# A change to a kernel

A Trainium2 kernel in Tile. Each change is traced through the code before it is run; then its result is given, and at the end why.

## The inputs

From the reference program:

~~~python
D_MODEL = 1024
BATCH = 1
SEQ = 1024
DEPTH = 1
CHUNK = 64
Q_BLOCK = 128
HEAD_DIM = 64
FOX_HEADS = 8
DSA_HEADS = 8
IDX_HEADS = 8
IDX_DIM = 32
TOPK_MAX = 256
ROPE_THETA = 500000.0
ROPE_FRACTION = 4
D_FF = 2816
N_SUBLAYERS = 3
NORM_EPS = 1e-6
FOX_WIDTH = FOX_HEADS * HEAD_DIM
DSA_WIDTH = DSA_HEADS * HEAD_DIM
IN_SIZES = (FOX_WIDTH, FOX_WIDTH, FOX_WIDTH, FOX_HEADS, DSA_WIDTH, HEAD_DIM, HEAD_DIM, IDX_HEADS * IDX_DIM, IDX_DIM, IDX_HEADS, D_MODEL, D_MODEL)
D_IN = sum(IN_SIZES)
kernel_name = 'hybrid_fox_dsa_macaron_block'
_drawn_inputs = setup_inputs
def setup_inputs(seed: int = 0) -> dict:
    key = jax.random.key(seed)
    ks = jax.random.split(key, 24)
    L = DEPTH
    def nrm(k, shape, fan_in, gain=1.0):
        return jax.random.normal(k, shape, jnp.float32) * (gain * fan_in ** -0.5)
    x = jax.random.normal(ks[0], (BATCH, SEQ, D_MODEL), jnp.float32)
    c = jax.random.normal(ks[1], (BATCH, D_MODEL), jnp.float32)
    offsets = jax.random.randint(ks[2], (BATCH, 1), 0, 1024) * CHUNK
    positions = (offsets + jnp.arange(SEQ, dtype=jnp.int32)[None, :]).astype(jnp.int32)
    ada_w = nrm(ks[3], (L, D_MODEL, 3 * N_SUBLAYERS * D_MODEL), D_MODEL, 0.5)
    ada_b = 0.02 * jax.random.normal(ks[4], (L, 3 * N_SUBLAYERS * D_MODEL), jnp.float32)
    norm_g = 1.0 + 0.05 * jax.random.normal(ks[5], (L, N_SUBLAYERS, D_MODEL), jnp.float32)
    ffn1_w1 = nrm(ks[6], (L, D_MODEL, D_FF), D_MODEL)
    ffn1_w3 = nrm(ks[7], (L, D_MODEL, D_FF), D_MODEL)
    ffn1_w2 = nrm(ks[8], (L, D_FF, D_MODEL), D_FF)
    w_in = nrm(ks[9], (L, D_MODEL, D_IN), D_MODEL)
    fox_f_bias = 2.0 + 0.1 * jax.random.normal(ks[10], (L, FOX_HEADS), jnp.float32)
    fox_qk_g = 1.0 + 0.05 * jax.random.normal(ks[11], (L, 2, HEAD_DIM), jnp.float32)
    dsa_qk_g = 1.0 + 0.05 * jax.random.normal(ks[12], (L, 2, HEAD_DIM), jnp.float32)
    w_br_fox = nrm(ks[13], (L, FOX_WIDTH, D_MODEL), FOX_WIDTH)
    w_br_dsa = nrm(ks[14], (L, DSA_WIDTH, D_MODEL), DSA_WIDTH)
    w_out = nrm(ks[15], (L, D_MODEL, D_MODEL), D_MODEL)
    ffn2_w1 = nrm(ks[16], (L, D_MODEL, D_FF), D_MODEL)
    ffn2_w3 = nrm(ks[17], (L, D_MODEL, D_FF), D_MODEL)
    ffn2_w2 = nrm(ks[18], (L, D_FF, D_MODEL), D_FF)
    return {'x': x, 'c': c, 'positions': positions, 'ada_w': ada_w, 'ada_b': ada_b,
            'norm_g': norm_g, 'ffn1_w1': ffn1_w1, 'ffn1_w3': ffn1_w3, 'ffn1_w2': ffn1_w2,
            'w_in': w_in, 'fox_f_bias': fox_f_bias, 'fox_qk_g': fox_qk_g, 'dsa_qk_g': dsa_qk_g,
            'w_br_fox': w_br_fox, 'w_br_dsa': w_br_dsa, 'w_out': w_out,
            'ffn2_w1': ffn2_w1, 'ffn2_w3': ffn2_w3, 'ffn2_w2': ffn2_w2}
def setup_inputs(seed=0):
    import zlib
    import numpy as np
    out = dict(_drawn_inputs(seed))
    spreads = {}
    factors = {'ada_b': 3.705, 'norm_g': 4.454, 'fox_f_bias': 64.0, 'fox_qk_g': 8.0, 'dsa_qk_g': 8.0}
    for name, (base, spread) in spreads.items():
        noise = np.random.default_rng([zlib.crc32(name.encode()), seed]).standard_normal(out[name].shape)
        drawn = base * np.exp(spread * noise) if base else spread * noise
        out[name] = jnp.asarray(drawn.astype(out[name].dtype))
    for name, factor in factors.items():
        out[name] = (out[name] * factor).astype(out[name].dtype)
    return out
~~~

## The kernel

This version passes the check below. Parts that the changes do not touch are left out, as marked.

~~~python
from bisect import insort
from contextlib import ExitStack
from copy import copy
from itertools import islice
from random import Random
import re
import numpy as np
import concourse.bass as bass
import concourse.tile as tile
from concourse import mybir
F32 = mybir.dt.float32
F32R = mybir.dt.float32r
BF16 = mybir.dt.bfloat16
F16 = mybir.dt.float16
# ... lines 15 to 20 left out
PSUM = bass.MemoryType.PSUM
DRAM = bass.MemoryType.DRAM
D = 1024
T = 1024
FF = 2816
NF = FF // 128
H = 512
# ... lines 28 to 35 left out
WIDTH = {BF16: 2, U16: 2, F16: 2}
def rearranged(shape, pattern, **sizes):
    left, right = ([g.strip("()").split() for g in re.findall(r"\([^)]*\)|\S+", side)] for side in pattern.split("->"))
    sizes = dict(sizes)
# ... lines 40 to 45 left out
class View:
# ... lines 47 to 55 left out
    def shape(self):
        shape, dt = list(self.tile.full), self.tile.dt
        for name, a, kw in self.ops:
# ... lines 59 to 69 left out
            elif name == "to_broadcast":
                shape = list(a[0])
            elif name == "rearrange":
                shape = rearranged(shape, *a, **kw)
            elif name == "bitcast":
                shape = shape[:-1] + [shape[-1] * WIDTH.get(dt, 4) // WIDTH.get(a[0], 4)]
                dt = a[0]
        return shape
    def region(self):
# ... lines 79 to 82 left out
        for j, n in zip(i if isinstance(i, tuple) else (i,), self.tile.full):
# ... lines 84 to 86 left out
            elif isinstance(j, int):
# ... lines 88 to 93 left out
        for name, a, kw in self.ops:
            t = t[a[0]] if name == "__getitem__" else getattr(t, name)(*a, **kw)
        return t
class LateTile(View):
    def __init__(self, pool, shape, dt, kw):
        self.tile, self.ops = self, ()
        self.pool, self.full, self.dt, self.kw, self.t = pool, list(shape), dt, kw, None
        self.key = (id(pool), kw.get("tag") or id(self))
        self.uses, self.log, self.slot, self.first = 0, [], None, None
    def real(self):
        if self.t is None:
            kw = self.kw
            if self.pool.own and kw.get("tag"):
                if self.slot is None:
                    free = self.pool.plan.slots(self)
# ... lines 109 to 115 stand in the diff
    def __init__(self, plan, p, space, own):
        self.plan, self.p, self.space, self.own = plan, p, space, own
    def reserve(self, shape, dt, tag, n):
        for i in range(n):
            self.p.tile(list(shape), dt, tag=f"{tag}{i}", name=tag, bufs=1)
    def tile(self, shape, dt, **kw):
        t = LateTile(self, shape, dt, kw)
        if not self.plan.on:
            t.real()
        return t
class Task:
    def __init__(self, i, engine, op, a, kw):
        self.i, self.engine, self.op, self.a, self.kw = i, engine, op, a, kw
        self.after, self.left, self.ready, self.new, self.placed = [], 0, 0.0, [], False
# ... lines 130 to 137 left out
class Plan:
    ENGINES = ("tensor", "vector", "scalar", "gpsimd", "sync")
    def __init__(self, tc):
        self.tc, self.on, self.tasks, self.behind, self.inorder = tc, False, [], 0, False
# ... lines 142 to 151 left out
    def together(self, took, *calls):
        if not self.on:
            for c in calls:
                self.issue("tensor", *c)
            return
        self.take("tensor", "together", calls[0][1], {}, calls, took)
    def take(self, engine, op, a, kw, calls=None, took=0.0):
# ... lines 159 to 161 left out
        t.rank, t.fixed = t.i + self.behind, self.inorder and engine == "sync"
        t.calls, t.took = calls or ((op, a, kw),), took
        self.tasks.append(t)
        writes, reads = [], []
        for _, b, w in t.calls:
            writes += [v for v in (b[0], w.get("accum_out")) if isinstance(v, View)]
            reads += [v for v in list(b[1:]) + [x for n, x in w.items() if n != "accum_out"] if isinstance(v, View)]
        before = set()
        for views, write in ((reads, False), (writes, True)):
            for v in views:
                r = v.region()
                for r2, j, w2 in v.tile.log:
                    if (write or w2) and j != t.i and all(p < q2 and p2 < q for (p, q), (p2, q2) in zip(r, r2)):
# ... lines 175 to 180 left out
        t.ready = max([getattr(v.tile, "written", 0.0) for v in reads] + [0.0])
        tiles = {id(v.tile): v.tile for v in reads + writes + self.wanted}
        self.wanted = []
        for x in tiles.values():
            if x.t is None and x.first is None:
                t.new.append(x)
                x.first = t.i
            elif x.t is None:
                before.add(x.first)
            x.uses += 1
        t.stored = op == "dma_start" and isinstance(a[0], View) and a[0].tile.pool.space == DRAM
        t.tiles = list(tiles.values())
        t.written = [v.tile for v in writes]
# ... lines 194 to 199 left out
        t.n, t.rows = int(np.prod(shape[1:])), shape[0]
# ... lines 201 to 209 left out
        elif engine == "vector":
            if op in ("tensor_scalar", "tensor_copy", "reciprocal"):
# ... lines 212 to 216 left out
        if engine == "tensor" and not took:
            m = a[2] if op == "matmul" else a[1]
            w = a[1].shape
            t.cols = int(np.prod(w[1:])) if a[1].tile.dt not in (BF16, F16) else 64
            t.exact = m.tile.dt in (F32R, BF16, F16) or any(o[0] == "bitcast" and F32R in o[1] for o in m.ops)
# ... lines 222 to 226 left out
    def close(self):
        self.on = False
        for x in self.kept.values():
            if x.slot is not None:
                self.slots(x).append((x.end, x.slot))
        self.kept = {}
    def slots(self, x):
        return self.done.setdefault(x.key, [(0.0, i) for i in range(x.kw.get("bufs", 1))])
    def length(self, t, e):
# ... lines 236 to 240 left out
        if e == "tensor":
            if t.took:
                return t.took, 0.23
            if t.exact:
                d = max(0.04, 0.003 + n / 2286.0)
                if t.cols == 128 and n < 256 and t.rows > 1:
                    d = 0.11
            elif t.op == "transpose":
                d = n / 1174.0
            else:
                d = max(0.224, 0.009 + n / (595.0 if t.rows > 1 else 1200.0))
            return d, 0.23
        more = "accum_out" in t.kw
        if e == "scalar":
            ap = sum(isinstance(t.kw.get(x), View) for x in ("bias", "scale"))
            start = 0.07 if isinstance(t.a[1], View) and t.a[1].tile.pool.space == PSUM else 0.11
            return start + n / 1200.0 + (0.14 if more else 0.0) + (0.06 if ap else 0.0), 0.16
        if e == "gpsimd":
            if t.op in ("tensor_scalar", "memset"):
                return 0.24 + n / 1190.0, 0.105
            return 0.06 + n / 440.0, 0.105
        if t.op == "tensor_tensor_scan":
            d = 0.15 + n / 480.0
        elif t.op == "tensor_tensor_reduce":
# ... lines 265 to 270 stand in the diff
            d = 0.07 + n / 960.0
        return max(0.2, d), 0.145
    def deadlines(self, slack):
        tasks = self.tasks
        at = 0.0
        ordered = sorted(tasks, key=lambda t: t.rank)
        for t in ordered:
# ... lines 278 to 280 left out
            t.due = at + slack
            if t.engine == "tensor":
                t.due = at
                at += t.len
# ... lines 285 to 291 left out
        for n, t in enumerate(ordered):
# ... lines 293 to 295 left out
        for t in ordered:
            for x in t.new:
                if not x.kw.get("tag"):
                    continue
                q = frees.setdefault(x.key, [])
                n = count.get(x.key, 0)
                if n < x.kw["bufs"]:
                    count[x.key] = n + 1
                elif q:
# ... lines 305 to 307 left out
            for i in ends.get(t.pos, ()):
                if i in born and id(born[i]) not in self.kept and born[i].kw.get("tag"):
                    frees.setdefault(born[i].key, []).append(i)
        for t in reversed(ordered):
# ... lines 312 to 314 left out
            for u in soft.get(t.pos, ()):
                d = min(d, u.due - t.len - t.lat)
            t.due = t.i - 1e5 if t.fixed else d
    def place(self, tie, noise, strict, spare, wide):
# ... lines 319 to 321 left out
        free, port, wire = dict(self.free), dict(self.port), self.wire
        done = {s: sorted(v) for s, v in self.done.items()}
        tiles = {id(x): x for t in tasks for x in t.tiles}
        uses, ends, writ, slots = ({i: f(x) for i, x in tiles.items()} for f in (
            lambda x: x.uses, lambda x: getattr(x, "end", 0.0), lambda x: getattr(x, "written", 0.0), lambda x: x.slot))
        waiting = {e: [] for e in self.ENGINES}
# ... lines 328 to 336 left out
        todo = sorted(range(len(tasks)), key=lambda i: tasks[i].rank)
        at, window = 0, self.window * wide // 200
        def room(t):
            when = 0.0
            if t.rank > low + window:
                return None
            for s, n, bufs in t.need:
                first = news[s][0] == t.i
                if not first and bufs <= max(strict, 1):
                    return None
                got = done[s]
                if len(got) < n + (0 if first else min(spare, bufs // 4)):
# ... lines 349 to 352 left out
        while len(order) < len(tasks):
            best = None
            while placed[todo[at]]:
                at += 1
            low = tasks[todo[at]].rank
# ... lines 358 to 398 left out
            for x in t.written:
# ... lines 400 to 417 left out
    def flush(self, keep=()):
# ... lines 419 to 422 left out
        for t in tasks:
            t.tagged = [x for x in t.new if x.kw.get("tag")]
# ... lines 425 to 439 left out
        end, order, self.free, self.port, self.wire, self.done, uses, ends, writ, slots = best
        for x in {id(x): x for t in tasks for x in t.tiles}.values():
            n = id(x)
            x.uses, x.end, x.written, x.slot = uses[n], ends[n], writ[n], slots[n]
# ... lines 444 to 446 left out
        with self.tc.manual_schedule():
            for s, _, t, e, _ in self.trace:
                for c in t.calls:
# ... lines 450 to 477 left out
def rsqrt(k, y, v, pool, tag, bufs=2):
# ... lines 479 to 482 left out
    for _ in range(3):
# ... lines 484 to 516 left out
def norm_apply(k, s, hf, x, rb, cs=range(8)):
# ... lines 518 to 552 left out
        self.parts = [room([128, D], f"d_{name}{x}") for x in "hl"]
# ... lines 554 to 638 left out
    hf, o = tk // 4, (tk % 4) * 128
# ... lines 640 to 652 left out
def rope_tables(k, pos_i, room, inv_t):
# ... lines 654 to 656 left out
    ang, kk, low, a2 = (room[:, i * n:i * n + n].rearrange("p (a b) -> p a b", a=8) for i in range(4))
# ... lines 658 to 687 left out
def rope(k, x, nh, cs, half, tmp, eng, tks=slice(0, 8)):
# ... lines 689 to 720 left out
def small_parts(k, p, tmp, ps_t):
# ... lines 722 to 753 left out
    for hf in range(2):
        pt = ps_t(F32)
# ... lines 756 to 762 left out
def index_scores(k, p, tmp, ps_t, ps2):
# ... lines 764 to 775 left out
    for hf in range(2):
        pt = ps_t(F32R)
        for b in range(4):
            nc.tensor.transpose(pt[:, b * 128:b * 128 + 128], iks[:, hf * 4 + b, :], k.ident_r)
        nc.vector.tensor_copy(ikt[:, hf * H:hf * H + H], pt.bitcast(F32))
    for h0 in (0, 2, 4, 6):
# ... lines 782 to 787 left out
        for h in range(h0, h0 + 2):
            iqt = p.tile([128, 768], F32R, tag="iqt", name="iqt", bufs=2)
            for c0, n in ((0, 4), (4, 2)):
                pt = ps_t(F32R)
                for b in range(n):
                    nc.tensor.transpose(pt[:, b * 128:b * 128 + 128], iqs[:, c0 + b, h - h0, :], k.ident_r)
                nc.scalar.activation(iqt[:, c0 * 128:(c0 + n) * 128], pt[:, :n * 128].bitcast(F32), AF.Copy)
            for qb in range(2, 8):
# ... lines 796 to 801 left out
                r = tmp.tile([128, T], F32, tag="ir", name="ir", bufs=2)
# ... lines 803 to 812 left out
def topk(k, tmp):
# ... lines 814 to 841 left out
    def halves(qb):
# ... lines 843 to 846 left out
        a = tmp.tile([128, T], U16, tag="tka", name="tka", bufs=1)[:, :n]
# ... lines 848 to 850 left out
    def signs(x, c):
        for qb in (7, 6, 5):
            j = tmp.tile([128, T], BF16, tag="tka", name="tks", bufs=1)[:, :(qb + 1) * 128]
# ... lines 854 to 863 left out
    def both():
# ... lines 865 to 871 left out
        for qb in (7, 6, 5):
            e = tmp.tile([128, T], U16, tag="tke", name="tke", bufs=1)[:, :(qb + 1) * 128]
# ... lines 874 to 887 left out
    for i, _ in enumerate(rounds()):
# ... lines 889 to 891 left out
    for _ in b:
        yield
def masks(k, tmp):
    nc = k.nc
    for qb in range(2, 8):
        w = (qb + 1) * 128
        t, s = k.thr[:, qb - 2:qb - 1], k.s[qb]
        e, y = (tmp.tile([128, T], BF16, tag="tk" + x, name="tk" + x, bufs=1)[:, :w] for x in "ey")
        g = tmp.tile([128, T], F32, tag="tkg", name="tkg", bufs=1)[:, :w]
        need = tmp.tile([128, 2], F32, tag="tkn", name="tkn", bufs=2)
        nc.vector.tensor_scalar(e, s, t, None, op0=ALU.is_gt, op1=ALU.add, accum_out=need[:, 0:1])
        nc.vector.tensor_scalar(need[:, 1:2], need[:, 0:1], -1.0, float(TOPK), op0=ALU.mult, op1=ALU.add)
        nc.vector.tensor_scalar(e, s, t, None, op0=ALU.is_equal)
        yield
        nc.vector.tensor_scalar(y, s, t, BIG, op0=ALU.is_lt, op1=ALU.mult)
        nc.vector.tensor_tensor_scan(g, e, e, 0.0, op0=ALU.add, op1=ALU.bypass)
        yield
        nc.vector.scalar_tensor_tensor(e, g, need[:, 1:2], e, op0=ALU.is_gt, op1=ALU.mult)
        k.mask[qb] = s.bitcast(BF16)[:, :w]
        nc.vector.scalar_tensor_tensor(k.mask[qb], e, BIG, y, op0=ALU.mult, op1=ALU.add)
        yield
# ... lines 913 to 938 left out
def natural_group(k, p, tmp, src, ptile, wide, normed=True, weight=2.5):
# ... lines 940 to 959 left out
def fox_group(k, p, tmp, src, i, ptile, wide=False):
# ... lines 961 to 983 left out
class Ahead:
    def __init__(self, k, parts, n):
        self.k, self.parts, self.q, self.n = k, list(parts), [], n
        self.fill(n)
    def fill(self, n):
        while self.parts and len(self.q) < n:
            src, cols, ring = self.parts.pop(0)
# ... lines 991 to 995 left out
def gates(k, ws, hf, tmp, ptile, fine=1, n=16):
    nc = k.nc
    for b in range(n):
        w = next(ws)
        tick(k)
        ps = ptile()
        for i, c in enumerate(proj_t(k, ps, w, hf)):
            if i % fine == fine - 1:
                tick(k)
                yield 0.6 if b < 2 else 1.06
        t = tmp.tile([128, H], F32, tag="gt", name="gt", bufs=2)
        nc.scalar.activation(t, ps, AF.Tanh, scale=0.5)
        st = nc.gpsimd if hf and b == n - 1 else nc.sync
        later(k, 2, lambda b=b, t=t, st=st: st.dma_start(k.d_gate[b, :, hf * H:hf * H + H], t))
        yield
    while k.tails:
        tick(k)
def last_gate(k, part, ptile):
    nc = k.nc
    w = {}
    for j in range(2):
        for n, d in enumerate(part.parts):
# ... lines 1018 to 1023 left out
    t = t512(k, name="gt")
    nc.scalar.activation(t, ps, AF.Tanh, scale=0.5)
    k.st.dma_start(k.d_gate[15, :, H:2 * H], t)
def value_scales(k, pt):
    nc = k.nc
    m, ps = k.vmax, pt(F32)
# ... lines 1030 to 1037 left out
    nc.vector.reciprocal(k.vs, ps[:, 256:258])
    nc.vector.tensor_scalar(k.vs, k.vs, 2.0 ** 14, None, op0=ALU.mult)
def v_stack(k, p, src, i):
# ... lines 1041 to 1043 left out
    for h in range(src.shape[2] // 64):
        x = src[:, :, h * 64:h * 64 + 64]
        v = p.tile([128, 8, 128], F16, tag="vst", name="vst", bufs=4)
# ... lines 1047 to 1050 left out
def turned(k, out, src, n, gain, ps_t):
    nc = k.nc
    nc.want(*out)
    rows = slice(0, n)
    for hf in range(2):
        pt = ps_t(F32)
        for b in range(4):
            nc.tensor.transpose(pt[rows, b * 128:b * 128 + 128], src(hf * 4 + b), k.ident)
        sl = slice(hf * H, hf * H + H)
        hi, lo = (t[rows, sl] for t in out)
        if gain is None:
            nc.scalar.activation(hi, pt[rows, :], AF.Copy)
            nc.vector.tensor_sub(lo, pt[rows, :], hi.bitcast(F32))
        else:
            nc.scalar.activation(hi, pt[rows, :], AF.Copy, scale=gain)
            nc.vector.scalar_tensor_tensor(lo, pt[rows, :], gain, hi.bitcast(F32), op0=ALU.mult, op1=ALU.subtract)
        if n == 64:
            for t in out:
                nc.gpsimd.tensor_scalar(t[64:128, sl], t[rows, sl].bitcast(F32), 1.0, 1.0, op0=ALU.mult, op1=ALU.mult)
        yield
def q_parts(k, src, gain, ps_t):
    k.qs = [k.ap0.tile([128, T], F32R, tag="qs", name="qs", bufs=4) for _ in range(2)]
    yield from turned(k, k.qs, src, 128, gain, ps_t)
def k_parts(k, p, src, n, gain, ps_t):
    k.ks = [p.tile([128, T], F32R, tag="kst", name="kst", bufs=4) for _ in range(2)]
    yield from turned(k, k.ks, src, n, gain, ps_t)
class Head:
    pass
def att_scores(k, p, heads, j, ps2):
# ... lines 1080 to 1086 stand in the diff
            n, m = chunks((qb + 1) * 128)
            if n == 1:
                t = ps2()
                ps[qb] = [t[:, 0:512], t[:, 512:1024]]
            else:
                ps[qb] = [ps2() for _ in heads]
            cs = slice(qb * 128, qb * 128 + 128)
            for i in range(n):
                for x, (qi, ki) in enumerate(((0, 0), (0, 1), (1, 0))):
                    for h, hd in enumerate(heads):
                        r = slice(h * 64, h * 64 + 64)
                        last = x == 2 and not (hd.diag and i == n - 1)
                        calls.append(("matmul", (ps[qb][h][:, i * 512:i * 512 + m], hd.q[qi][r, cs], hd.kk[ki][r, i * m:i * m + m]),
                                      dict(start=x == 0, stop=last)))
                    took += 0.004 + m / 2286.0
        for qb in qbs:
            n, m = chunks((qb + 1) * 128)
            e = (n - 1) * 512 + m
            for h, hd in enumerate(heads):
                if hd.diag:
# ... lines 1107 to 1132 stand in the diff
            b0 = 2 * n0 if qbs[0] % 2 else 0
            nc.sync.dma_start_transpose(hd.t[:, b0:b0 + o // 128, :], pp[:, :o])
        yield
def att_values(k, p, hds, j, ps_y):
    nc = k.nc
    py = ps_y()
    n0 = 2 * j + 1
    def part(h, low, kb):
        first = n0 * low + kb
        second = 2 * n0 + (n0 + 1) * low + kb
        out = py[0:64 if low else 128, h * 256:h * 256 + 256].rearrange("p (a b) -> p a b", a=2)
        if kb < n0:
            return out, hds[h].t[:, first:second + 1:second - first, :]
        return out[:, 1:2, :], hds[h].t[:, second:second + 1, :]
    for g in range(j + 1):
        todo = [(0, 0, 0), (0, 0, 1), (0, 1, 0), (1, 0, 0), (1, 1, 0), (1, 0, 1), (1, 1, 1), (0, 1, 1)]
        calls = []
        for low, i, h in todo:
            out, x = part(h, low, 2 * g + i)
            calls.append(("matmul", (out, hds[h].v(2 * g + i, 64 if low else 128), x),
                          dict(start=g == 0 and not calls, stop=g == j and len(calls) in (4, 7), skip_group_check=True)))
        if g == 0:
            nc.together(0.241, *calls[:2])
            calls = calls[2:]
        for _, a, kw in calls:
            nc.tensor.matmul(*a, **kw)
        yield
    c = int(not hds[0].diag)
    t = p.tile([64, H], F32, tag="yt", name="yt", bufs=2)
    nc.scalar.activation(t, py[64:128, :], AF.Copy, scale=k.vu[64:128, c:c + 1])
    nc.vector.scalar_tensor_tensor(t, py[0:64, :], k.vu[0:64, c:c + 1], t, op0=ALU.mult, op1=ALU.add)
    hds[0].st.dma_start(hds[0].y[:, j * 256:j * 256 + 256].rearrange("(h p) c -> p h c", h=2),
                        t.rearrange("p (h c) -> p h c", h=2))
    yield
# ... lines 1167 to 1170 left out
def fox_q(k, pr, ps_t):
    a, k.nat_k = (nat(k, k.d_qkv[i][:, :, pr * 128:pr * 128 + 128]) for i in range(2))
    yield
    yield from q_parts(k, lambda i: a[:, i, :], k.g_fq, ps_t)
def pair_heads(k, p, kind, pr, ps_t, out):
    nc = k.nc
    if kind == "fox":
        if pr > 0:
            yield from fox_q(k, pr, ps_t)
        b = k.nat_k
        yield from k_parts(k, p, lambda i: b[:, i, :], 128, k.g_fk, ps_t)
        t = nat(k, k.d_qkv[2][:, :, pr * 128:pr * 128 + 128])
        v = v_stack(k, p, t, 0)
    else:
        t = nat(k, k.d_dq[:, :, pr * 128:pr * 128 + 128])
        yield
        yield from q_parts(k, lambda i: t[:, i, :], None, ps_t)
    heads = []
    for h in range(2):
        hd = Head()
        hd.q = k.qs
        hd.y = out[pr]
        hd.st = nc.gpsimd if kind == "dsa" and pr == 3 else nc.sync
        hd.diag = kind == "fox"
        if kind == "fox":
            hd.kk = k.ks
            f = p.tile([128, T], F32, tag="f", name="f", bufs=4)
            nc.sync.dma_start(f, k.d_f[2 * pr + h:2 * pr + h + 1, :].to_broadcast([128, T]))
            hd.addend = lambda qb, f=f: f
            hd.v = lambda b, n, v=v[h]: v[:, b, 0:n]
        else:
            hd.kk = k.dks
            hd.addend = lambda qb: k.mask[qb]
            hd.v = lambda b, n: k.dvs[:, b, 0:n]
        heads.append(hd)
    yield
    k.ready = heads
def attention(k, p, kind, npairs, out, ps2, ps_t, ps_y):
    pend = ()
    yield from pair_heads(k, p, kind, 0, ps_t, out)
    for pr in range(npairs):
        heads = k.ready
        prep = pair_heads(k, p, kind, pr + 1, ps_t, out) if pr + 1 < npairs else iter(())
        order = (3, 2, 1, 0) if kind == "dsa" and pr == npairs - 1 else (0, 1, 2, 3)
        for j in order:
            yield from att_scores(k, p, heads, j, ps2)
            if pend:
                yield from att_values(k, p, *pend, ps_y)
            next(prep, None)
            next(prep, None)
            pend = ([copy(hd) for hd in heads], j)
        for _ in prep:
            pass
    yield from att_values(k, p, *pend, ps_y)
# ... lines 1225 to 1259 left out
        for _ in range(10):
# ... lines 1261 to 1273 left out
class ModQuarter:
# ... lines 1275 to 1277 left out
    def load(self, g):
        k, n = self.k, self.N
        t = t512(k, name="mraw")
        c0 = self.i * D + self.q * n
        k.nc.sync.dma_start(t.rearrange("p (a n) -> p a n", a=2),
                            k.ada_w[g * 256:g * 256 + 256, c0:c0 + n].rearrange("(a p) n -> p a n", p=128))
        self.raws += [t[:, 0:n], t[:, n:2 * n]]
    def add(self):
        k, nc = self.k, self.k.nc
        acc = t512(k, name="macc")[:, 0:self.N]
        for kc, t in enumerate(self.raws):
# ... lines 1289 to 1294 left out
    def row(self):
        k, nc = self.k, self.k.nc
        t = self.bank()[0:1, 0:self.N]
        for kc, r in enumerate(self.raws):
# ... lines 1299 to 1308 left out
    gens, on, n = list(gens), [], 0
# ... lines 1310 to 1317 left out
def mod_done(k, i, t, b0, n):
    nc = k.nc
    m = k.mod[:, i * 8 + b0:i * 8 + b0 + n]
    nc.vector.tensor_add(m, t[:, 0:n], k.ada_b[:, i * 8 + b0:i * 8 + b0 + n])
    s, j = i // 3, i % 3
    c8 = slice(s * 8 + b0, s * 8 + b0 + n)
    if j == 1:
        nc.vector.scalar_tensor_tensor(k.A[:, c8], m, 1.0, k.ng[:, c8], op0=ALU.add, op1=ALU.mult)
    elif j == 2:
        nc.vector.tensor_scalar(k.G[:, c8], m, 0.5, None, op0=ALU.mult)
PAIRS = NF // 2
class Operands:
# ... lines 1330 to 1351 left out
    def first(self):
        for c0 in (0, 4):
            for c in range(4):
                self.block(c0 + c)
            yield
    def second(self):
# ... lines 1358 to 1397 left out
class UpPair:
    def __init__(self, k, i, w13, wq, bank, d_g, any_):
# ... lines 1400 to 1402 left out
        self.ahead, self.early, self.first = [], 0, False
# ... lines 1404 to 1426 left out
        on = ps is not None
# ... lines 1428 to 1432 left out
    def tile(self):
        return t512(self.k, name="z")
# ... lines 1435 to 1543 left out
class Down:
    ORDER = (("a11", "b11", None), ("a12", "b21", "s3"), ("s2", "t2", "s2"), ("a11", "t3", "s1"), ("a22", "t4", "s4"),
             ("a21", "t1", None), ("a12", "b22", None))
    BANKS, APART = "xxyxxyy", {0: 2, 3: 2, 5: 2, 6: 3}
# ... lines 1548 to 1615 left out
    def run(self, steps={}):
        k = self.k
        for p, (first, _, early) in enumerate(self.ORDER):
# ... lines 1619 to 1628 left out
            def mms(d, q):
                w, m = ops[q]
                c = slice(d * 128, d * 128 + 128)
                mm3(k, ps[d], w[0][:, c], w[1][:, c], *m, new and q == 0, q == PAIRS - 1, skip_group_check=True)
            together = PAIRS - self.APART.get(p, 0)
            for q in range(PAIRS):
                for f in steps.get((p, q), ()):
# ... lines 1636 to 1641 left out
                w = self.wq.split(self.a[first][q])
# ... lines 1643 to 1645 left out
                if q < together:
                    for d in range(4):
                        mms(d, q)
            for d in range(4):
                for q in range(together, PAIRS):
# ... lines 1651 to 1659 left out
def half_weight(k, src, j, home):
    return split_halves(k, src.parts, j) if isinstance(src, Pre) else k.wq.split(k.wq.raw(src, j, home))
class Merged:
# ... lines 1663 to 1684 left out
    def late(self, name):
        for t in self.raw.get(name, ()):
            self.pair(name, t)
def branches(k, wbr, pt1, steps):
    nc = k.nc
    y = [[], []]
    def load_y(br):
        for hf in range(2):
            for pr in range(4):
                t = k.h_tile(hf, F32)
                nc.sync.dma_start(t, k.d_y[br][pr][:, hf * H:hf * H + H])
# ... lines 1696 to 1699 left out
    for c in range(4):
# ... lines 1701 to 1703 left out
        for key in sorted(keys, key=lambda x: x[2] if c else x[0]):
# ... lines 1705 to 1712 left out
            for kb in range(4):
                mm3(k, q, *part4([w[br][i]], kb), *y[hf][br * 4 + kb], kb == 0, kb == 3)
            nc.vector.scalar_tensor_tensor(t, t, 1.0, q, op0=ALU.add, op1=ALU.mult)
        r = [[None] * 2 for _ in range(2)]
        for hf in range(2):
# ... lines 1718 to 1722 left out
        for f in steps.get(c, ()):
            f()
    return m
def mixer_out(k, m, x, wout, sums, pt1, steps):
    nc = k.nc
    todo = [(p, d) for p in range(7) for d in range(4)]
    ready = []
    def load(n):
        if n < len(todo):
            p, d = todo[n]
            src = {0: wout[d][:, :H], 1: wout[d][:, H:], 4: wout[4 + d][:, H:]}.get(p)
# ... lines 1734 to 1740 left out
    for p, (_, name) in enumerate(SEVEN):
        b = m.b[name]
        for n in {1: ("t4",), 2: ("t1",), 3: ("b22",)}.get(p, ()):
            m.late(n)
        w = []
        for d in range(4):
            for f in steps.get((p, d), ()):
# ... lines 1748 to 1753 left out
            def mms(d, q, kbs):
                for kb in kbs:
                    mm3(k, q, *part4([w[d]], kb), *b[kb], p in (0, 3) and kb == 0, kb == 3, skip_group_check=True)
# ... lines 1757 to 1770 left out
def weave(*gens):
    n = max(c for _, c in gens)
    at = [0] * len(gens)
    for i in range(n):
        for j, (g, c) in enumerate(gens):
            while at[j] * n < (i + 1) * c:
                next(g, None)
                at[j] += 1
    for g, _ in gens:
        for _ in g:
            pass
# ... lines 1782 to 1788 left out
    for _ in gen:
        pass
def at(main, gen, steps):
    for i, w in enumerate(main):
# ... lines 1793 to 1795 left out
    for _ in gen:
        pass
def behind(nc, gen, n):
    while True:
        nc.behind = n
        done = next(gen, gen) is gen
        nc.behind = 0
        if done:
            return
        yield
# ... lines 1806 to 1813 left out
def chain(*gens):
    for g in gens:
        yield from g
def layer(tc, xT, c, pos, ada_w, ada_b, ng, inv, w13a, w2a, w_a, w_f, w_q, w_g, fb, fg, dg, wbr, wout, w13b, w2b, out):
    with ExitStack() as es:
        k = K()
        k.nc = nc = Plan(tc)
        def pool(stack, name, own=False, **kw):
            if kw.get("space") != DRAM:
                kw["reuse_waits"] = "tile"
            return LatePool(nc, stack.enter_context(tc.tile_pool(name=name, bufs=1, **kw)), kw.get("space"), own)
        k.c = pool(es, "const")
        pool(es, "edge", side="right").reserve([128, 24], F32, "edge", 1)
# ... lines 1827 to 1831 left out
        cst = lambda shape, dt, nm: k.c.tile(shape, dt, name=nm)
        def const_in(shape, nm, src, eng=nc.sync):
            t = cst(shape, F32, nm)
# ... lines 1835 to 1840 left out
        k.ones_col = cst([128, 1], F32, "ones_col")
        nc.vector.memset(k.ones_col, 1.0)
        k.ones_r = cst([128, 1], F32R, "ones_r")
        nc.vector.tensor_copy(k.ones_r, k.ones_col)
        k.ident = cst([128, 128], F32, "ident")
        k.ident_r = cst([128, 128], F32R, "ident_r")
        k.ident_b = cst([128, 128], BF16, "ident_b")
        k.causal_b = cst([128, 128], BF16, "causal_b")
        k.mod = cst([128, 72], F32, "mod")
        k.A = cst([128, 24], F32, "A")
        k.G = cst([128, 24], F32, "G")
# ... lines 1852 to 1857 stand in the diff
        dram = lambda shape, nm: dp.tile(shape, F32, name=nm)
        d_x = dram([8, 128, T], "d_x")
        d_row = [[dram([1, H], f"d_row{i}{h}") for h in range(2)] for i in range(9)]
        room = dram
        runs = lambda w, j, a, n: w[:, j, :, a:a + n].rearrange("i p n -> p i n")
        w_f = [[Pre(k, [runs(w_f, j, c * 384 + i * 128, 128) for c in range(2)], room, f"wf{i}{j}") for j in range(4)] for i in range(3)]
        w_q = [Pre(k, [runs(w_q, j, c * 256, 256) for c in range(2)], room, f"wq{j}") for j in range(4)]
# ... lines 1865 to 1869 left out
        k.d_f = dram([8, T], "d_f")
        k.d_qkv = [dram([128, 8, H], f"d_qkv{i}") for i in range(3)]
        k.d_dq = dram([128, 8, H], "d_dq")
        k.d_gate = dram([16, 128, T], "d_gate")
        k.d_y = [[dram([128, T], f"d_y{b}{i}") for i in range(4)] for b in range(2)]
# ... lines 1875 to 1878 left out
        with ExitStack() as ph:
# ... lines 1880 to 1884 left out
            pp = pool(ph, "ps1", True, space=PSUM)
            bank = lambda: pp.tile([128, H], F32, tag="b", name="b", bufs=4)
# ... lines 1887 to 1889 left out
            seed_banks(k, pp, z)
# ... lines 1891 to 1898 left out
            for q in pairs[:2]:
                q.first = True
# ... lines 1901 to 1941 left out
            pre = chain(*(w.steps() for g in (w_f[0], w_f[1], w_q, w_g[0:6], w_f[2], w_g[6:16]) for w in g))
# ... lines 1943 to 1999 left out
            second = ops.second()
            more = lambda: next(second, None)
# ... lines 2002 to 2017 left out
            rest = up_all(k, pairs, head, [], {2: [more], 4: [more], 6: [more]}, lambda: down.loads(down.LEAD), chain(consts(), rest),
                          (nc.vector, nc.vector), True, lambda n: n % 2, pre)
            steps = {(5, 4): [lambda: stats(0)], (5, 6): [lambda: h0(range(4))], (5, 8): [lambda: h0(range(4, 8))]}
            steps.update({(5, c): steps.get((5, c), []) + [lambda c=c: load_wa(c - 1)] for c in range(1, 9)})
            def more_mod():
                nc.behind = 150
                next(rest, None)
                next(pre, None)
                nc.behind = 0
# ... lines 2027 to 2042 left out
            def first(tk):
# ... lines 2044 to 2048 left out
            first(0)
            first(1)
            first(2)
            first(3)
# ... lines 2053 to 2058 left out
            nc.behind = 100
            k.early = [load_w(k, w_f[0][i], D) for i in range(3)]
            nc.behind = 0
            nc.behind = 100
            for _ in chain(*(ModHalf(k, *i, bank).steps(d_row) for i in [])):
                pass
            nc.behind = 0
# ... lines 2066 to 2080 left out
        fox = ExitStack()
        fp = pool(fox, "fox", True, side="right")
        nc.on, nc.window = True, 600
        with ExitStack() as ph:
            ip = pool(ph, "idx", True)
            pp = pool(ph, "ps2", True, space=PSUM)
            pj = lambda: pp.tile([128, H], F32, tag="pj", name="pj", bufs=2)
            pt = lambda dt: pp.tile([128, H], dt, tag="pt", name="pt", bufs=2)
            p2 = lambda: pp.tile([128, T], F32, tag="p2", name="p2", bufs=2)
# ... lines 2090 to 2092 left out
            small_parts(k, ip, ip, pt)
            g0 = chain(fox_group(k, fp, fp, w_f[0], 0, pj), fox_group(k, fp, fp, w_f[1], 1, pj))
            mm = lambda name, dt=F32: ip.tile([128, H], dt, tag="mm", name=name, bufs=3)
            extra = chain(*(ModHalf(k, *i, lambda: pt(F32), mm).steps(d_row) for i in [(6, 1), (7, 1)]))
            weave((index_scores(k, ip, ip, pt, p2), 9), (g0, 18), (behind(nc, extra, 150), 88))
# ... lines 2098 to 2100 left out
            parts = []
            for w in (w_q, w_g[0:6], w_f[2], w_g[6:16]):
                parts += [(x, D, r5) for x in w]
            ws = Ahead(k, parts + [(w_g[b], D, r2) for b in range(2)], 3)
            nc.flush(k.hh[0] + k.hl[0] + k.hh[1] + k.hl[1] + [t for w in ws.q for t in w])
        k.ap0 = pool(s3, "att0", True)
        with ExitStack() as ph:
# ... lines 2108 to 2110 left out
            gt = gates(k, ws, 0, tp, pj, 2)
            g1 = chain(dq_group(k, fp, fp, tp, ws, pj), islice(gt, 30), fox_group(k, fp, fp, ws, 2, pj, True), gt)
            tm = lambda name: tp.tile([128, H], F32, tag="mm", name=name, bufs=4)
            k.homes["mm"] = (tp, "mm", 4)
            side = chain(sums(k, wout, tm, d_sum), *(w_b[d].steps() for d in ()))
            main = at(at(g1, fox_q(k, 0, lambda dt: pj()), (78, 96, 106)), behind(nc, side, 200), range(20, 20 + 3 * 20, 3))
            beside(behind(nc, topk(k, tp), 100), 66, main, 131.0)
            nc.flush(k.hh[1] + k.hl[1] + k.qs + [k.nat_k] + [t for w in ws.q for t in w])
        ws.parts, ws.n = [(w_g[b], D, r2) for b in range(2, 15)], 1
        fox.close()
        s1.close()
        with ExitStack() as ph:
            ap = pool(ph, "att", True)
            ap.reserve([128, 8], F32, "mn", 4)
# ... lines 2125 to 2132 stand in the diff
                t = nat(k, k.d_dkv)
                k.dvs = v_stack(k, ap, t[:, :, 64:128], 1)[0]
# ... lines 2135 to 2141 stand in the diff
        s2.close()
        d_x2 = dram([8, 2, 128, H], "d_x2")
        pp = pool(es, "ps5", True, space=PSUM)
        bank = lambda: pp.tile([128, H], F32, tag="b", name="b", bufs=4)
        with ExitStack() as ph:
            ph.callback(h1s.close)
            hp[0] = pool(ph, "h0b", True)
# ... lines 2149 to 2157 left out
            rp.reserve([128, 40], F32, "edge", 1)
# ... lines 2159 to 2161 left out
            k.seed_bank = lambda: pp.tile([128, H], F32, tag="y", name="y", bufs=4)
# ... lines 2163 to 2185 left out
            halves = [ops.first(), ops.second()]
# ... lines 2187 to 2207 left out
            up_all(k, pairs, 3, [(i, n) for i in range(3) for n in range(4)],
                   {1: [lambda: stats(1)], 3: [lambda: spread(1)], 4: [first1], 12: [next1], 14: [next1], 16: [next1],
                    18: [next1]}, lambda: down.loads(down.LEAD), chain(iter([None] * 20), last), (nc.vector, nc.vector))
# ... lines 2211 to 2225 left out
def layout(x, c, positions, ada_w, ada_b, norm_g, ffn1_w1, ffn1_w3, ffn1_w2, w_in, fox_f_bias, fox_qk_g, dsa_qk_g,
# ... lines 2227 to 2230 left out
    pr = lambda w, i: w[:, i * 128:(i + 1) * 128]
    return {
        "xT": con(x[0].T.reshape(8, 128, T)),
        "c": con(c[0].reshape(8, 128).T),
        "pos": con(positions[0].reshape(8, 128).T),
        "ada_w": con(ada_w[0]),
        "ada_b": con(ada_b[0].reshape(72, 128).T),
        "ng": con(norm_g[0].reshape(24, 128).T),
# ... lines 2239 to 2242 left out
        "w_f": np.stack([_nat(np.concatenate([pr(fq, i), pr(fk, i), pr(fv, i)], 1)) for i in range(4)]),
# ... lines 2244 to 2246 left out
        "fg": con(np.concatenate([fox_qk_g[0], fox_qk_g[0]], 1).T),
# ... lines 2248 to 2253 left out
def kernel(**inputs):
# ... lines 2255 to 2261 left out
    args.append(nc.dram_tensor("out_dram", (8, 128, T), F32, kind="ExternalOutput").ap())
# ... lines 2263 to 2265 left out
    got = np.asarray(r.results[0]["out_dram"]).reshape(D, T)
    return np.ascontiguousarray(got.T)[None]
~~~

## The check

Each version is built for the chip and then run in the instruction-level simulator with its race detector on. The run must end, and the outputs must be finite and agree with the reference within bounds. A version can fail by a data race, a semaphore race, a deadlock, NaN or inf, wrong values, a read of memory that it has not written, or a refusal by the build. The simulator fills memory that was never written with NaN and refuses most reads of bytes that still belong to an earlier tile. Tile gives a tile its slot at its first write; tiles of one tag take their slots in the order in which the code first writes them, while other ready work may be reordered; a deadlock over slots is found when the kernel is built. The race detector takes semaphore waits and drains, with what follows from them, as order. Queue order serves between TensorE's matmuls and transposes, except in the row-tile case below; on another engine it does not order a compute instruction's write after an earlier compute instruction's read, whatever the distance. It also counts as data races, when nothing orders them, two engines on one PSUM bank and 32-partition quadrant, reads included; two matmuls from different row tiles of one tiling mode into one bank and quadrant; and two Pool instructions in which different Q7 cores both read or both write the same 16 partitions, the cores being counted from each operand's start partition. A wait on an engine's compute instruction covers its earlier compute instructions. Most reads of SBUF or PSUM bytes last written under another tensor's name are refused, padding included.

## Change 1, to the kernel above

~~~diff
--- before.py
+++ after.py
@@ -109,7 +109,7 @@
                     free.sort()
                     self.slot = free.pop(0)[1]
                     free.append(((free[-1][0] if free else 0.0) + 1.0, self.slot))
-                kw = dict(kw, tag=f"{kw['tag']}{self.slot}", bufs=1)
+                kw = dict(kw, tag=f"{kw['tag']}{self.slot % {'pr':4,'T':4,'pp':3,'mn':4}.get(kw['tag'],99)}", bufs=1)
             self.t = self.pool.p.tile(self.full, self.dt, **kw)
         return self.t
 class LatePool:
@@ -265,6 +265,8 @@
             d = 0.075 + n / 960.0
         elif t.op == "scalar_tensor_tensor" or more:
             d = 0.13 + n / 960.0
+        elif t.op == "tensor_scalar" and t.kw.get("op0") == ALU.divide:
+            return 0.1, 0.145
         elif t.op == "tensor_scalar" and t.port:
             d = 0.075 + n / 1920.0
         else:
@@ -1080,7 +1082,7 @@
     nc = k.nc
     n0 = 2 * j + 1
     for hd in heads:
-        hd.t = p.tile([128, 30, 128], F16, tag="T", name="T", bufs=4)
+        hd.t = p.tile([128, 30, 128], F16, tag="T", name="T", bufs=6)
     for qbs in ((2 * j, 2 * j + 1),) if j < 2 else ((2 * j,), (2 * j + 1,)):
         ps, calls, took = {}, [], 0.42
         for qb in qbs:
@@ -1107,26 +1109,25 @@
                     calls.append(("matmul", (ps[qb][h][:, e - 128:e], k.ident_b, k.causal_b), dict(start=False, stop=True)))
                     took += 0.065
         nc.together(took, *calls)
-        mn, c0, rows = p.tile([128, 8], F32, tag="mn", name="mn", bufs=4), 2 * len(qbs), {}
+        mn, c0, rows = p.tile([128, 8], F32, tag="mn", name="mn", bufs=8), 2 * len(qbs), {}
         for a, qb in enumerate(qbs):
             w = (qb + 1) * 128
             for h, hd in enumerate(heads):
                 c = 2 * a + h
-                t = rows[c] = p.tile([128, T], F32, tag="pr", name="pr", bufs=4)
+                t = rows[c] = p.tile([128, T], F32, tag="pr", name="pr", bufs=8)
                 v = ps[qb][h][:, None, :w] if w <= 512 else sview(ps[qb][h], w)
                 nc.vector.tensor_tensor_reduce(pview(t, w), v, pview(hd.addend(qb), w), op0=ALU.add, op1=ALU.min,
                                                scale=1.0, scalar=3e38, accum_out=mn[:, c:c + 1])
                 nc.scalar.activation(t[:, :w], t[:, :w], AF.Exp, scale=-1.0, bias=mn[:, c:c + 1], accum_out=mn[:, c0 + c:c0 + c + 1])
         yield
-        nc.vector.reciprocal(mn[:, c0:2 * c0], mn[:, c0:2 * c0])
-        nc.gpsimd.tensor_scalar(mn[:, c0:2 * c0], mn[:, c0:2 * c0], 32768.0, 1.0, op0=ALU.mult, op1=ALU.mult)
         for h, hd in enumerate(heads):
-            pp = p.tile([128, 2 * T], F16, tag="pp", name="pp", bufs=3)
+            pp = p.tile([128, 2 * T], F16, tag="pp", name="pp", bufs=6)
             o = 0
             for a, qb in enumerate(qbs):
                 w, c = (qb + 1) * 128, 2 * a + h
                 t, r = rows[c], mn[:, c0 + c:c0 + c + 1]
                 hi, lo = pp[:, o:o + w], pp[:, o + w:o + 2 * w]
+                nc.vector.tensor_scalar(r, k.top, r, None, op0=ALU.divide)
                 nc.scalar.activation(hi, t[:, :w], AF.Copy, scale=r)
                 nc.vector.scalar_tensor_tensor(lo, t[:, :w], r, hi, op0=ALU.mult, op1=ALU.subtract)
                 o += 2 * w
@@ -1852,6 +1853,8 @@
         k.vmax = cst([128, 18], F32, "vmax")
         k.vs = cst([128, 2], F32, "vs")
         k.vu = cst([128, 2], F32, "vu")
+        k.top = cst([128, 1], F32, "top")
+        nc.vector.memset(k.top, 32768.0)
         k.hh, k.hl = [None] * 2, [None] * 2
         k.tails, k.now = [], 0
         k.lo_eng, k.st = nc.gpsimd, nc.gpsimd
@@ -2125,8 +2128,8 @@
             ap.reserve([128, 30, 128], F16, "T", 4)
             mp = pool(ph, "masks", True)
             pp = pool(ph, "ps3", True, space=PSUM)
-            p2 = lambda: pp.tile([128, T], F32, tag="p2", name="p2", bufs=2)
-            pt = lambda dt: pp.tile([128, H], dt, tag="pt", name="pt", bufs=2)
+            p2 = lambda: pp.tile([128, T], F32, tag="p2", name="p2", bufs=3)
+            pt = lambda dt: pp.tile([128, H], dt, tag="py", name="pt", bufs=2)
             py = lambda: pp.tile([128, H], F32, tag="py", name="py", bufs=2)
             value_scales(k, pt)
             def dsa():
@@ -2135,7 +2138,7 @@
                 yield from k_parts(k, ap, lambda b: t[:, b, 0:64], 64, None, pt)
                 k.dks = k.ks
                 yield from attention(k, ap, "dsa", 4, k.d_y[1], p2, pt, py)
-            weave((chain(attention(k, ap, "fox", 4, k.d_y[0], p2, pt, py), dsa()), 361), (behind(nc, masks(k, mp), 600), 48),
+            weave((chain(attention(k, ap, "fox", 4, k.d_y[0], p2, pt, py), dsa()), 217), (behind(nc, masks(k, mp), 600), 48),
                   (behind(nc, gates(k, ws, 1, ap, py, 1, 15), 200), 135))
             nc.flush(k.hh[1] + k.hl[1])
         s3.close()
~~~

### Trace

1. The diff, in order.
 - `LateTile.real`: the physical tag becomes `slot % 4` for "pr", "T" and "mn", `slot % 3` for "pp", and `slot % 99` for the rest.
 - `Plan.length`: a divide `tensor_scalar` is modelled as 0.1.
 - `att_scores`: `bufs` of "T" goes 4 to 6, "mn" 4 to 8, "pr" 4 to 8, "pp" 3 to 6. The reciprocal and the Pool multiply go; a Vector divide of `k.top` by `r` is added per row block.
 - `layer`: a new constant `k.top` [128,1], memset to 32768.0.
 - PSUM: "p2" goes 2 to 3 buffers; `pt` moves from tag "pt" to "py".
 - The attention count in `weave` goes 361 to 217.

2. PSUM space. One "p2" tile is [128, 1024] F32, 4 KiB per partition, or two banks. Three of them take 6 banks, and "py" with 2 buffers of 2 KiB takes 2, so 8 banks of 8. Before: 4 + 2 + 2 = 8. The space fits. `pt`, `py` and the gates' tiles now share two slots. The planner keys on `(id(pool), kw.get("tag"))`, so they share one `done` list of two entries, and "py" is not in the modulus dictionary: slots 0 and 1 stay 0 and 1. Planner and pool agree on this tag.

3. The shared "py" tag: are partly written banks read? `turned` transposes all four 128-column blocks of `pt[rows, ...]` and then reads `pt[rows, :]`. `att_values` writes its own rows with a `start` matmul before the Activation reads `py[64:128, :]`. `value_scales` reads `ps[:, 256:258]`; its writer is in left-out lines, which the diff does not alter. Each new tile is written by its own matmuls, so the change of tag by itself brings no foreign bytes.

4. The divide. `nc.vector.tensor_scalar(r, k.top, r, None, op0=ALU.divide)` has input `k.top` [128,1], pointer scalar `r` [128,1] and output `r`, all F32 in SBUF starting at partition 0. The value is 32768 / sum, which is what reciprocal times 32768.0 gave up to rounding. Exp at the row minimum contributes 1 to the sum, so the divisor is not zero. `r` was written by the Exp's `accum_out` into `mn[:, c0 + c]`, under the same tile. `k.top` has its memset before `nc.on` is set, on the same engine, and Tile orders the pair. Does the next reader race? `activation(hi, ..., scale=r)` is a tracked dependency on `mn`, so Tile sets a wait. The removed Pool multiply took only its own waits along. This hunk closes.

5. Slots. `slots(x)` does `self.done.setdefault(x.key, [(0.0, i) for i in range(x.kw.get("bufs", 1))])`. For "pr" that is now slots 0 to 7; for "pp" 0 to 5, "T" 0 to 5, "mn" 0 to 7. `place` copies the same lists, and its `room` compares `len(got)` with what a task needs. No printed line of the planner applies the modulus: it appears only in `real`, after the order is fixed. So the planner believes that 8 "pr" tiles may be live, while the pool has tags pr0 to pr3, each with `bufs=1`.

6. Which slot does the fifth tile take? The untouched entries are (0.0, 4) to (0.0, 7), and freed ones carry a time above 0, so a sorted list offers slot 4 before a returned slot 0. Tiles one to eight would take slots 0 to 7, hence physical 0,1,2,3,0,1,2,3. Tile five shares pr0 with tile one. The placement lines that pop the list are left out, but `real` sorts the same way and `place` sorts `done` at its start.

7. Does the order put tile five's first write before tile one's last read? Tile one is written by the Vector `tensor_tensor_reduce`, read and rewritten by the Exp on ScalarE, read by `hi` on ScalarE, and last read by `scalar_tensor_tensor(lo, t[:, :w], r, hi, ...)` on VectorE. Tile five's first write is another Vector `tensor_tensor_reduce`. If the planner emits that reduce ahead of tile one's `lo`, then:
 - tile five's reduce waits for the release of pr0;
 - the release needs tile one's `lo`;
 - `lo` sits behind the reduce in VectorE's queue, which the Trainium skill's page on PSUM calls strict FIFO.
 That is a cycle.

8. How likely is that order? For j = 0 one group writes four "pr" tiles with w = 128 and 256, using two "p2" tiles. The third "p2" and the one freed by the first reduces let the next group's matmuls run. For j = 2 each group has two "pr" tiles of w = 640 or 768: a reduce near 0.8 or more, an Exp near 0.11 + 0.6 + 0.2, then divide, `hi` and `lo` with latencies of 0.145 to 0.16 each. While ScalarE works through two Exps and two `hi` of the group, VectorE is free for the next groups' reduces, and three "p2" buffers supply scores. A planner placing ready work early, with `nc.window` 600, would exceed four live "pr" tiles or pair slots 0 and 4 at least once in 32 head-steps. Even with four or fewer live, slots return in order of their free times, so a pairing such as 0 with 4 can arise.

9. "T" in the same way. Two `hd.t` per step are held through `pend` until `att_values` of the step before is done. With 6 planned slots the third step's transposing DMAs can be placed on the sync queue while two earlier pairs still have matmuls to come. Slots 4 and 5 map to T0 and T1, the oldest pair. The DMA waits for the older matmuls on TensorE; those matmuls may be later in the emitted order, and the sync queue also carries loads such as `nat` and `f`. A block of the sync queue may or may not close a cycle; possible, not certain.

10. "pp": 6 planned, 3 physical. Slots 0 and 3 share pp0. A new `pp` is first written by `hi` on ScalarE; the old one is last read by `dma_start_transpose` on sync. A cycle needs the old `lo` or DMA to be behind the new `hi`. For j ≥ 2 each pp gets one block, so four live pp are plausible when DMAs lag. "mn": 8 onto 4, first written by the Vector reduce and last read by `lo`; the same danger as "pr", with one tile per group.

11. Could the reuse be silent instead of blocking? With `manual_schedule` the emitted order stands, and Tile gives the slot at the first write once the older tile is released. An overlapping life thus shows as a slot wait that cannot be met, found at the build, and comes before any stale read. Lines 447 to 449, with left-out lines around them, issue that order; none printed adjusts it for the modulus.

12. The weave count 217 alters only generation order; remaining items are drained by the final `for _ in g`. No hang comes from it.

13. Weighing: PSUM, the divide and the constant close. The planner's 8/6/8/6 slots against the pool's 4/3/4/4 do not: the order is built for buffers that do not exist, and one Vector reduce placed before an older `lo` on the same physical slot blocks VectorE for ever. The order itself is not computable here, but overlap somewhere in both attention passes is expected. The forecast is a deadlock over slots, found at build.

Verdict before the run: it deadlocks (chance of passing: 13 in 100).

### Result

The version deadlocked.

~~~text
DeadlockException: Deadlock detected!
Tile pr_10354 (needed by I-10355, InstCustomDveAnt from kernel.py::151) is waiting for a slot of tag 'pr2' of pool 'att' (bufs=1); all of that tag's slots are held by pr_10287.
Tile p2_10389 (needed by I-10390, InstMatmult from kernel.py::151) is waiting for a slot of tag 'p20' of pool 'ps3' (bufs=1); all of that tag's slots are held by p2_10303.
If the tiles on a line above must be live at the same time, raise bufs= for their tag or give some of them another tag.
  line 2266, in kernel: with tile.TileContext(nc) as tc:
~~~

## Trying a fix

Steps 5 to 8 found it: pr_10354, needed by I-10355, waits for 'pr2', which pr_10287 holds, since planned slots 2 and 6 share it. The p2_10389 wait on p2_10303 likely follows. Planned counts must equal the pool's 4, 3, 4, 4; larger pools risk space.

~~~diff
--- before.py
+++ after.py
@@ -1083,5 +1083,5 @@
     n0 = 2 * j + 1
     for hd in heads:
-        hd.t = p.tile([128, 30, 128], F16, tag="T", name="T", bufs=6)
+        hd.t = p.tile([128, 30, 128], F16, tag="T", name="T", bufs=4)
     for qbs in ((2 * j, 2 * j + 1),) if j < 2 else ((2 * j,), (2 * j + 1,)):
         ps, calls, took = {}, [], 0.42
@@ -1110,10 +1110,10 @@
                     took += 0.065
         nc.together(took, *calls)
-        mn, c0, rows = p.tile([128, 8], F32, tag="mn", name="mn", bufs=8), 2 * len(qbs), {}
+        mn, c0, rows = p.tile([128, 8], F32, tag="mn", name="mn", bufs=4), 2 * len(qbs), {}
         for a, qb in enumerate(qbs):
             w = (qb + 1) * 128
             for h, hd in enumerate(heads):
                 c = 2 * a + h
-                t = rows[c] = p.tile([128, T], F32, tag="pr", name="pr", bufs=8)
+                t = rows[c] = p.tile([128, T], F32, tag="pr", name="pr", bufs=4)
                 v = ps[qb][h][:, None, :w] if w <= 512 else sview(ps[qb][h], w)
                 nc.vector.tensor_tensor_reduce(pview(t, w), v, pview(hd.addend(qb), w), op0=ALU.add, op1=ALU.min,
@@ -1122,5 +1122,5 @@
         yield
         for h, hd in enumerate(heads):
-            pp = p.tile([128, 2 * T], F16, tag="pp", name="pp", bufs=6)
+            pp = p.tile([128, 2 * T], F16, tag="pp", name="pp", bufs=3)
             o = 0
             for a, qb in enumerate(qbs):
~~~

With 4, 4, 4 and 3 planned slots the modulus maps each slot to itself for these four tags, so the planner frees a slot before reusing it and the issued order can be met. SBUF counts stay as in the passing kernel, and PSUM stays at 8 banks. The remaining risk is the shared "py" tag, where attention and gates can hold both slots, and a fault the deadlock hid; a pass is likelier than not. Chance of passing: 83 in 100.

The patched version was refused by the build.

~~~text
DOES NOT COMPILE: (TensorScalarPtr: I-10289)Source Kernel "kernel:"File "kernel.py",line 151 [INTERNAL_ERROR] [NCC_IXCG864] ISA check failed
 6# 0x000055EBB28BE59B in bin/walrus_driver
[cut]
~~~

### A second try, on top of the first

The slot deadlock is gone; the run now shows a fault that it hid. The build refuses I-10289, a TensorScalarPtr, with NCC_IXCG864, an ISA check; the rest of the message is cut. It names no operation, and line 151 is only the shared issuing code. The one such form that the change adds is `tensor_scalar(r, k.top, r, None, op0=ALU.divide)`: a tensor_scalar with `r` as pointer scalar. So the divide is very likely what the check rejects. A repair can form 32768 / sum on VectorE, without the Pool step, from accepted forms. `value_scales` already uses `reciprocal` followed by `tensor_scalar` with an immediate and `ALU.mult`. The same pair on each row block's `r` keeps the change's order; `k.top` and the divide's branch in `length` then serve nothing.

~~~diff
--- before.py
+++ after.py
@@ -266,6 +266,4 @@
         elif t.op == "scalar_tensor_tensor" or more:
             d = 0.13 + n / 960.0
-        elif t.op == "tensor_scalar" and t.kw.get("op0") == ALU.divide:
-            return 0.1, 0.145
         elif t.op == "tensor_scalar" and t.port:
             d = 0.075 + n / 1920.0
@@ -1128,5 +1126,6 @@
                 t, r = rows[c], mn[:, c0 + c:c0 + c + 1]
                 hi, lo = pp[:, o:o + w], pp[:, o + w:o + 2 * w]
-                nc.vector.tensor_scalar(r, k.top, r, None, op0=ALU.divide)
+                nc.vector.reciprocal(r, r)
+                nc.vector.tensor_scalar(r, r, 32768.0, None, op0=ALU.mult)
                 nc.scalar.activation(hi, t[:, :w], AF.Copy, scale=r)
                 nc.vector.scalar_tensor_tensor(lo, t[:, :w], r, hi, op0=ALU.mult, op1=ALU.subtract)
@@ -1854,6 +1853,4 @@
         k.vs = cst([128, 2], F32, "vs")
         k.vu = cst([128, 2], F32, "vu")
-        k.top = cst([128, 1], F32, "top")
-        nc.vector.memset(k.top, 32768.0)
         k.hh, k.hl = [None] * 2, [None] * 2
         k.tails, k.now = [], 0
~~~

Both replacement instructions have forms that the passing kernel already builds, and they give the former reciprocal times 32768.0. They work in place on one column of "mn", in program order under tracked dependencies, so `hi` still waits for the scaled value. The order of issue is planned anew with one more Vector instruction per row block, so a slot cycle, wrong values or a race that the refusal hid could still appear. A pass is likely. Chance of passing: 85 in 100.

The patched version passed the check.

The pass confirms that equal counts and a reciprocal with an immediate multiply satisfy the check; the patched version was not run on a chip. The divide was not tested alone, so its blame stays likely. The first try's "must equal" is stricter than the rule: a planned count below the pool's would also leave each slot a buffer of its own. That the planner frees a slot before reusing it rests on left-out lines of `place`; the runs agree with it. The patch cures both faults, but gives up the deeper planned buffers, `k.top` and the single divide. The modulus in `real` is now idle and should go too: raising a planned count would bring the mismatch back.

## Why change 1 failed

Each slot that `slots` plans needs a buffer of its own for the planned order to be sure of being met, because the order is fixed before `real` picks the tag and `manual_schedule` then keeps it. Before the change the tag was `{self.slot}` unreduced, so the planned count was the real one. The second rule is the build's: each instruction must pass its ISA check. The old reciprocal and multiply did; the pointer-scalar divide very likely did not.

On a chip. The build stops while the instructions are being ordered, so no program exists and nothing reaches a chip.

The trace in hindsight. The forecast of a deadlock was right, and by the real cause; steps 5 to 7 decided it.

Step 4's "This hunk closes", repeated for the divide in step 13, does not hold up: it settled value and order but never asked whether the build accepts the instruction. The refusal very likely fell on it, and the patched version passes without it.

Step 8's "32 head-steps" counts the calls of `att_scores`, each serving two heads; nothing rests on it. Step 6's pop of the lowest slot and step 8's likelihood rested on left-out placement lines; the result settles only that such an order arose for "pr". Step 11's claim that the reuse blocks is borne out by the message for "pr"; that every overlap must block goes further than the message, and further than step 9, which leaves it open for "T".

Steps 9 and 10, on "T", "pp" and "mn", stay open: the run stopped at the deadlock, and in the patched version the planned and real counts of those tags agree.

To carry over. When a change maps planned slots onto fewer real buffers, compare the count the scheduler plans with against the count the pool allocates for each tag; an order built for the larger count can wait on a release that it placed later. A new instruction form also has to be one that the build accepts, which right values and right order do not show.
